# Vector-engine ordering waits in the weight-combination steps of the Strassen up and down projections

A Trainium2 kernel in raw Bass, reviewed for correctness before it was run.

## The reference

~~~python
import math
import jax, jax.numpy as jnp
from jax import lax
import numpy as np
D_MODEL = 2048
BATCH = 1
SEQ = 512
DEPTH = 1
RNN_WIDTH = D_MODEL // 2
RNN_BLOCKS = 16
RNN_BLOCK_DIM = RNN_WIDTH // RNN_BLOCKS
CONV_WIDTH = 4
LRU_C = 8.0
N_HEADS = 8
HEAD_DIM = 128
ATTN_WIDTH = N_HEADS * HEAD_DIM
IDX_HEADS = 16
IDX_DIM = 64
INDEX_TOPK_MAX = 256
Q_BLOCK = 64
D_FF = 4 * D_MODEL
NORM_EPS = 1e-6
SPLITS = (RNN_WIDTH, RNN_WIDTH, ATTN_WIDTH, ATTN_WIDTH, ATTN_WIDTH,
          IDX_HEADS * IDX_DIM, IDX_DIM, IDX_HEADS, D_MODEL, D_MODEL)
D_IN = sum(SPLITS)
SPLIT_OFFSETS = tuple(int(o) for o in np.cumsum(SPLITS)[:-1])
kernel_name = 'hybrid_rglru_dsa_gated_block'
def rms_norm(x, g):
    xf = x.astype(jnp.float32)
    y = xf * lax.rsqrt(jnp.mean(xf * xf, axis=-1, keepdims=True) + NORM_EPS)
    return (y * g.astype(jnp.float32)).astype(x.dtype)
def causal_depthwise_conv(x, w, b):
    S = x.shape[1]
    xp = jnp.pad(x, ((0, 0), (CONV_WIDTH - 1, 0), (0, 0)))
    y = b
    for j in range(CONV_WIDTH):
        y = y + w[j] * xp[:, j:j + S]
    return y
def block_diag_linear(x, w, b):
    B, S, C = x.shape
    xb = x.reshape(B, S, RNN_BLOCKS, RNN_BLOCK_DIM)
    y = jnp.einsum('bsnd,nde->bsne', xb, w).reshape(B, S, C)
    return y + b
def rg_lru(x, w_r, b_r, w_i, b_i, lam):
    xf = x.astype(jnp.float32)
    r = jax.nn.sigmoid(block_diag_linear(xf, w_r.astype(jnp.float32), b_r.astype(jnp.float32)))
    i = jax.nn.sigmoid(block_diag_linear(xf, w_i.astype(jnp.float32), b_i.astype(jnp.float32)))
    log_a = -LRU_C * r * jax.nn.softplus(-lam.astype(jnp.float32))
    a = jnp.exp(log_a)
    mult = jnp.sqrt(-jnp.expm1(2.0 * log_a))
    u = mult * i * xf
    def combine(left, right):
        a1, b1 = left
        a2, b2 = right
        return a1 * a2, a2 * b1 + b2
    _, h = lax.associative_scan(combine, (a, u), axis=1)
    return h.astype(x.dtype)
def dsa_sparse_attention(q, k, v, iq, ik, iw, slopes):
    B, S = q.shape[0], q.shape[1]
    n_keys = S
    topk = min(INDEX_TOPK_MAX, n_keys // 4)
    n_blocks = S // Q_BLOCK
    key_pos = jnp.arange(S, dtype=jnp.int32)
    idx_scale = IDX_DIM ** -0.5
    w_scale = IDX_HEADS ** -0.5
    attn_scale = HEAD_DIM ** -0.5
    def one_block(blk):
        start = blk * Q_BLOCK
        qb = lax.dynamic_slice_in_dim(q, start, Q_BLOCK, axis=1)
        iqb = lax.dynamic_slice_in_dim(iq, start, Q_BLOCK, axis=1)
        iwb = lax.dynamic_slice_in_dim(iw, start, Q_BLOCK, axis=1)
        q_pos = start + jnp.arange(Q_BLOCK, dtype=jnp.int32)
        logits = jnp.einsum('bqhd,bsd->bqhs', iqb, ik).astype(jnp.float32) * idx_scale
        index_score = jnp.einsum('bqhs,bqh->bqs', jax.nn.relu(logits),
                                 iwb.astype(jnp.float32) * w_scale)
        causal = key_pos[None, :] <= q_pos[:, None]
        index_score = jnp.where(causal[None], index_score, -jnp.inf)
        _, sel = lax.top_k(index_score, topk)
        k_sel = jax.vmap(lambda kk, ii: kk[ii])(k, sel)
        v_sel = jax.vmap(lambda vv, ii: vv[ii])(v, sel)
        s = jnp.einsum('bqhd,bqkhd->bhqk', qb, k_sel).astype(jnp.float32) * attn_scale
        dist = (q_pos[None, :, None] - sel).astype(jnp.float32)
        s = s - slopes[None, :, None, None] * dist[:, None]
        valid = sel <= q_pos[None, :, None]
        s = jnp.where(valid[:, None], s, -jnp.inf)
        p = jax.nn.softmax(s, axis=-1).astype(v.dtype)
        o = jnp.einsum('bhqk,bqkhd->bqhd', p, v_sel)
        return o.reshape(B, Q_BLOCK, N_HEADS * HEAD_DIM)
    out = lax.map(one_block, jnp.arange(n_blocks, dtype=jnp.int32))
    return out.transpose(1, 0, 2, 3).reshape(B, S, N_HEADS * HEAD_DIM)
def setup_inputs(seed: int = 0) -> dict:
    key = jax.random.key(seed)
    ks = jax.random.split(key, 20)
    f32 = jnp.float32
    def nrm(k, shape, fan_in):
        return jax.random.normal(k, shape, f32) * (fan_in ** -0.5)
    x = jax.random.normal(ks[0], (BATCH, SEQ, D_MODEL), f32)
    norm_mix_g = 1.0 + 0.02 * jax.random.normal(ks[1], (DEPTH, D_MODEL), f32)
    w_in = nrm(ks[2], (DEPTH, D_MODEL, D_IN), D_MODEL)
    conv_w = nrm(ks[3], (DEPTH, CONV_WIDTH, RNN_WIDTH), CONV_WIDTH)
    conv_b = 0.02 * jax.random.normal(ks[4], (DEPTH, RNN_WIDTH), f32)
    w_rg_r = nrm(ks[5], (DEPTH, RNN_BLOCKS, RNN_BLOCK_DIM, RNN_BLOCK_DIM), RNN_BLOCK_DIM)
    b_rg_r = 0.02 * jax.random.normal(ks[6], (DEPTH, RNN_WIDTH), f32)
    w_rg_i = nrm(ks[7], (DEPTH, RNN_BLOCKS, RNN_BLOCK_DIM, RNN_BLOCK_DIM), RNN_BLOCK_DIM)
    b_rg_i = 0.02 * jax.random.normal(ks[8], (DEPTH, RNN_WIDTH), f32)
    u = jax.random.uniform(ks[9], (DEPTH, RNN_WIDTH), f32, 0.9, 0.999)
    a0 = u ** (1.0 / LRU_C)
    lru_lambda = jnp.log(a0) - jnp.log1p(-a0)
    w_branch_rnn = nrm(ks[10], (DEPTH, RNN_WIDTH, D_MODEL), RNN_WIDTH)
    w_branch_attn = nrm(ks[11], (DEPTH, ATTN_WIDTH, D_MODEL), ATTN_WIDTH)
    w_out = nrm(ks[12], (DEPTH, D_MODEL, D_MODEL), D_MODEL)
    norm_mlp_g = 1.0 + 0.02 * jax.random.normal(ks[13], (DEPTH, D_MODEL), f32)
    w_mlp_up = nrm(ks[14], (DEPTH, D_MODEL, D_FF), D_MODEL)
    w_mlp_down = nrm(ks[15], (DEPTH, D_FF, D_MODEL), D_FF)
    norm_final_g = 1.0 + 0.02 * jax.random.normal(ks[16], (D_MODEL,), f32)
    return {'x': x, 'norm_mix_g': norm_mix_g, 'w_in': w_in, 'conv_w': conv_w,
            'conv_b': conv_b, 'w_rg_r': w_rg_r, 'b_rg_r': b_rg_r, 'w_rg_i': w_rg_i,
            'b_rg_i': b_rg_i, 'lru_lambda': lru_lambda, 'w_branch_rnn': w_branch_rnn,
            'w_branch_attn': w_branch_attn, 'w_out': w_out, 'norm_mlp_g': norm_mlp_g,
            'w_mlp_up': w_mlp_up, 'w_mlp_down': w_mlp_down, 'norm_final_g': norm_final_g}
def reference(x, norm_mix_g, w_in, conv_w, conv_b, w_rg_r, b_rg_r, w_rg_i, b_rg_i,
              lru_lambda, w_branch_rnn, w_branch_attn, w_out, norm_mlp_g,
              w_mlp_up, w_mlp_down, norm_final_g):
    B, S, _ = x.shape
    slopes = 2.0 ** (-8.0 * jnp.arange(1, N_HEADS + 1, dtype=jnp.float32) / N_HEADS)
    h = x
    for l in range(DEPTH):
        u = rms_norm(h, norm_mix_g[l])
        proj = u @ w_in[l]
        (rx, rgate, q, k, v, iq, ik, iw, gate_a, gate_b) = jnp.split(proj, SPLIT_OFFSETS, axis=-1)
        xc = causal_depthwise_conv(rx, conv_w[l], conv_b[l])
        ya = rg_lru(xc, w_rg_r[l], b_rg_r[l], w_rg_i[l], b_rg_i[l], lru_lambda[l]) * jax.nn.gelu(rgate)
        yb = dsa_sparse_attention(q.reshape(B, S, N_HEADS, HEAD_DIM),
                                  k.reshape(B, S, N_HEADS, HEAD_DIM),
                                  v.reshape(B, S, N_HEADS, HEAD_DIM),
                                  iq.reshape(B, S, IDX_HEADS, IDX_DIM), ik, iw, slopes)
        mixed = (jax.nn.sigmoid(gate_a) * (ya @ w_branch_rnn[l])
                 + jax.nn.sigmoid(gate_b) * (yb @ w_branch_attn[l]))
        h = h + mixed @ w_out[l]
        u = rms_norm(h, norm_mlp_g[l])
        h = h + jnp.square(jax.nn.relu(u @ w_mlp_up[l])) @ w_mlp_down[l]
    return rms_norm(h, norm_final_g)
_drawn_inputs = setup_inputs
def setup_inputs(seed=0):
    import zlib
    import numpy as np
    out = dict(_drawn_inputs(seed))
    spreads = {}
    factors = {'b_rg_r': 48.384, 'b_rg_i': 36.994, 'norm_mlp_g': 3.154, 'norm_final_g': 8.465}
    for name, (base, spread) in spreads.items():
        noise = np.random.default_rng([zlib.crc32(name.encode()), seed]).standard_normal(out[name].shape)
        drawn = base * np.exp(spread * noise) if base else spread * noise
        out[name] = __import__('jax').numpy.asarray(drawn.astype(out[name].dtype))
    for name, factor in factors.items():
        out[name] = (out[name] * factor).astype(out[name].dtype)
    return out
~~~

## The kernel before

This version failed with a data race:

~~~text
RaceCondition: Single-core race (core 0)
WRITE(up_a0_116) without proper synchronization with prior op READ(up_a0_116) which is DVE instruction #669, but this WRITE is only synchronized with DVE instructions through #667.
Prior Instruction I-4867 : DVE TensorTensor wait:S[up_hi]>=1 out=[dt.float32r@uwlo0_125_set:[[1024, 128], [1, 1024]]] in=[dt.float32@up_a0_116_set:[[2048, 128], [256, 8], [1, 128]], dt.float32@uwhi0_121_set:[[1024, 128], [1, 1024]]] op=AluOpType.subtract  update:S[up_lo]++1
Current Instruction I-4870 : DVE TensorTensor wait:S[up_add]>=1 out=[dt.float32@up_a0_116_set:[[2048, 128], [256, 8], [1, 128]]] in=[dt.float32@up_e_120_set:[[1024, 128], [1, 1024]], dt.float32@up_b0_118_set+128:[[2048, 128], [256, 8], [1, 128]]] op=AluOpType.add  update:S[up_add]++1
~~~

Parts that the change does not touch are left out, as marked.

~~~python
import numpy as np
import concourse.bass as bass
from concourse import mybir
F32 = mybir.dt.float32
F32R = mybir.dt.float32r
ACT = mybir.ActivationFunctionType
ALU = mybir.AluOpType
AX = mybir.AxisListType
P = 128
S = 512
D = 2048
RNN = D // 2
HEADS = 8
HD = 128
IDX_HEADS = 16
IDX_DIM = 64
D_FF = 4 * D
TOPK = min(256, S // 4)
LRU_C = 8.0
EPS = 1e-6
TT = S // P
KD = D // P
KR = RNN // P
PAD = 4
RXW = S + PAD
C_RX, C_RG, C_Q, C_K, C_V = 0, RNN, 2 * RNN, 3 * RNN, 4 * RNN
C_IQ = 5 * RNN
C_IK = C_IQ + IDX_HEADS * IDX_DIM
C_GA = C_IK + IDX_DIM + IDX_HEADS
C_GB = C_GA + D
IKW = IDX_DIM + IDX_HEADS
U_IQRX = 1
U_RG = U_IQRX + 16
U_GA = U_RG + 8
U_WR = U_GA + 16
U_HD = U_WR + 8
U_GB = U_HD + 24
U_WO = U_GB + 24
U_ML = U_WO + 16
PAIRS = D_FF // 256
KP = KD // 2
GROUPS = PAIRS // 4
B_IQRX = 1
B_RG = B_IQRX + 16
B_GA = B_RG + 8
B_WR = B_GA + 16
B_HD = B_WR + 16
B_GB = B_HD + 24
B_WO = B_GB + 32
B_ML = B_WO + 16
PRODUCTS = ["A11 B11", "S1 T1", "S2 T2", "A12 B21", "S3 T3", "S4 B22", "A22 T4"]
AT = "ACABACA"
A11, S1, S2, A12, S3, S4, A22 = range(7)
NEG = -3.0e38
CHUNK_W = [P * (t + 1) for t in range(TT)]
CHUNK_O = [sum(CHUNK_W[:t]) for t in range(TT)]
PACKED = sum(CHUNK_W)
PR_GMLP, PR_CW, PR_CB, PR_BR, PR_BI, PR_LAM = 0, 16, 48, 56, 64, 72
PR_ROWS = 80
LRU_DVE = ["conv0", "conv1", "conv2", "conv3", "asq", "var", "gated", "u", "scan", "y", "lo"]
LRU_ACT = ["r", "i", "a", "th", "mult", "hi"]
# ... lines 62 to 65 left out
class Semaphores:
    def __init__(self, nc):
        self.x_in = [nc.alloc_semaphore(f"x_in{t}") for t in range(TT)]
        self.gmix_in = nc.alloc_semaphore("gmix_in")
        self.ik_hi = nc.alloc_semaphore("ik_hi")
        self.ik_lo = nc.alloc_semaphore("ik_lo")
        self.iq_hi = nc.alloc_semaphore("iq_hi")
        self.kq_hi = nc.alloc_semaphore("kq_hi")
        self.fin_g = nc.alloc_semaphore("fin_g")
        self.fin_sum = nc.alloc_semaphore("fin_sum")
        self.par_in = nc.alloc_semaphore("par_in")
        self.g_in = nc.alloc_semaphore("g_in")
        self.ikd_in = nc.alloc_semaphore("ikd_in")
        self.bd_in = nc.alloc_semaphore("bd_in")
        self.h_in = nc.alloc_semaphore("h_in")
        self.out_st = nc.alloc_semaphore("out_st")
        self.ident_ok = nc.alloc_semaphore("ident_ok")
        self.zeros_ok = nc.alloc_semaphore("zeros_ok")
        self.mask_ok = nc.alloc_semaphore("mask_ok")
        self.par_t = nc.alloc_semaphore("par_t")
        self.par_ok = nc.alloc_semaphore("par_ok")
        self.lam_step = nc.alloc_semaphore("lam_step")
        self.x_ready = nc.alloc_semaphore("x_ready")
        self.xs_ready = nc.alloc_semaphore("xs_ready")
        self.ss_ready = nc.alloc_semaphore("ss_ready")
        self.rs_ready = nc.alloc_semaphore("rs_ready")
        self.feat_t = nc.alloc_semaphore("feat_t")
        self.feat_hi = nc.alloc_semaphore("feat_hi")
        self.feat_lo = nc.alloc_semaphore("feat_lo")
        self.hi_ready = nc.alloc_semaphore("hi_ready")
        self.lo_ready = nc.alloc_semaphore("lo_ready")
        self.quarter = nc.alloc_semaphore("quarter")
        self.drained = nc.alloc_semaphore("drained")
        self.iwt = nc.alloc_semaphore("iwt")
        self.iw_ok = nc.alloc_semaphore("iw_ok")
        self.idx_mm = nc.alloc_semaphore("idx_mm")
        self.relu_done = nc.alloc_semaphore("relu_done")
        self.acc_done = nc.alloc_semaphore("acc_done")
        self.topk_step = nc.alloc_semaphore("topk_step")
        self.sel_ok = nc.alloc_semaphore("sel_ok")
        self.lru_mm = nc.alloc_semaphore("lru_mm")
        self.lru_v = nc.alloc_semaphore("lru_v")
        self.lru_a = nc.alloc_semaphore("lru_a")
        self.scores_ready = nc.alloc_semaphore("scores_ready")
        self.biased = nc.alloc_semaphore("biased")
        self.negmax = nc.alloc_semaphore("negmax")
        self.exped = nc.alloc_semaphore("exped")
        self.recip = nc.alloc_semaphore("recip")
        self.normed = nc.alloc_semaphore("normed")
        self.p_t = nc.alloc_semaphore("p_t")
        self.pt_done = nc.alloc_semaphore("pt_done")
        self.v_t = nc.alloc_semaphore("v_t")
        self.vt_ok = nc.alloc_semaphore("vt_ok")
        self.av_ready = nc.alloc_semaphore("av_ready")
        self.yb_done = nc.alloc_semaphore("yb_done")
        self.yb_hi = nc.alloc_semaphore("yb_hi")
        self.yb_lo = nc.alloc_semaphore("yb_lo")
        self.mix_ok = nc.alloc_semaphore("mix_ok")
        self.mix_hi = nc.alloc_semaphore("mix_hi")
        self.mix_lo = nc.alloc_semaphore("mix_lo")
        self.h_sp = nc.alloc_semaphore("h_sp")
        self.h_re = nc.alloc_semaphore("h_re")
        self.ss2_ok = nc.alloc_semaphore("ss2_ok")
        self.rs2_ok = nc.alloc_semaphore("rs2_ok")
        self.st_t = nc.alloc_semaphore("st_t")
        self.st_raw = nc.alloc_semaphore("st_raw")
        self.st_add = nc.alloc_semaphore("st_add")
        self.st_hi = nc.alloc_semaphore("st_hi")
        self.st_lo = nc.alloc_semaphore("st_lo")
        self.up_a = [nc.alloc_semaphore(f"up_a{k}") for k in range(2)]
        self.up_b = [nc.alloc_semaphore(f"up_b{k}") for k in range(2)]
        self.up_add = nc.alloc_semaphore("up_add")
        self.up_hi = nc.alloc_semaphore("up_hi")
        self.up_lo = nc.alloc_semaphore("up_lo")
        self.up_mm = nc.alloc_semaphore("up_mm")
        self.up_snap = nc.alloc_semaphore("up_snap")
        self.up_c = nc.alloc_semaphore("up_c")
        self.up_relu = nc.alloc_semaphore("up_relu")
        self.up_sq = nc.alloc_semaphore("up_sq")
        self.hs_add = nc.alloc_semaphore("hs_add")
        self.hs_hi = nc.alloc_semaphore("hs_hi")
        self.hs_lo = nc.alloc_semaphore("hs_lo")
        self.hs_sp = [nc.alloc_semaphore(f"hs_sp{k}") for k in range(2)]
        self.dn_s = [nc.alloc_semaphore(f"dn_s{q}") for q in range(7)]
        self.dn_b11 = [nc.alloc_semaphore(f"dn_b11{k}") for k in range(2)]
        self.dn_b12 = [nc.alloc_semaphore(f"dn_b12{k}") for k in range(2)]
        self.dn_b21 = nc.alloc_semaphore("dn_b21")
        self.dn_b22 = nc.alloc_semaphore("dn_b22")
        self.dn_add = nc.alloc_semaphore("dn_add")
        self.dn_hi = nc.alloc_semaphore("dn_hi")
        self.dn_lo = nc.alloc_semaphore("dn_lo")
        self.dn_mm = nc.alloc_semaphore("dn_mm")
        self.dn_v = nc.alloc_semaphore("dn_v")
        self.dn_a = nc.alloc_semaphore("dn_a")
        self.dn_p = nc.alloc_semaphore("dn_p")
        self.fin_ss = nc.alloc_semaphore("fin_ss")
        self.fin_rs = nc.alloc_semaphore("fin_rs")
        self.fin_ok = nc.alloc_semaphore("fin_ok")
        self.fin_half = nc.alloc_semaphore("fin_half")
        self.raw_in = [nc.alloc_semaphore(f"raw_in{k}") for k in range(2)]
def hybrid_block(nc, x, g_mix, w_in, conv_w, conv_b, w_r, b_r, w_i, b_i, lam, w_br, w_ba, w_out,
                 g_mlp, w_up, w_down, g_fin, out):
    KB = 1024
    BASE = (nc.sbuf_base + 63) // 64 * 64
    def at(name, kb, shape, dt):
        return nc.alloc_sbuf_tensor_at(name, shape, dt, offset=BASE + int(kb * KB))
    raw = [at(f"raw{s}", 8 * s, [P, 2048], F32) for s in range(2)]
    whi = [at(f"whi{s}", 16 + 8 * s, [P, 2048], F32R) for s in range(2)]
# ... lines 174 to 214 left out
    HALF = S // 2
# ... lines 216 to 263 left out
    stream = [nc.alloc_psum_tensor(f"stream{b}", [P, S], F32) for b in range(4)]
    aux = [nc.alloc_psum_tensor(f"aux{b}", [P, S], F32) for b in range(4)]
# ... lines 266 to 274 left out
    hhi_d = nc.dram_tensor("hhi_d", [PAIRS, P, 7, HALF], F32, kind="Internal").ap()
    hlo_d = nc.dram_tensor("hlo_d", [PAIRS, P, 7, HALF], F32, kind="Internal").ap()
    h_d = nc.dram_tensor("h_d", [S, D], F32, kind="Internal").ap().rearrange("(t p) d -> p t d", p=P)
# ... lines 278 to 293 left out
    def up_bank(u, j):
        return bank[4 * (u % 2) + "ABC".index(AT[j])]
    def dn_parts(n, hf):
        c = slice(2 * hf, 2 * hf + 2)
        b11, b12, b21, b22, e = d11[n][:, c], d12[n][:, c], d21[:, c], d22[:, c], dn_e[hf][:]
        return b11, b12, b21, b22, [b11, e, b11, b21, b12, b22, e]
    def dn_bank(n, j, r):
# ... lines 301 to 306 left out
    def _(sp):
        def load(n, slot, dst, src):
            if not isinstance(n, int) or n >= 2:
                sp.wait_ge(s.lo_ready, n - 1)
            sp.dma_start(dst, src).then_inc(raw_in[slot], 16)
# ... lines 312 to 338 left out
        def up_load(i, u, first):
            k = u % 2
            if not first or u >= 2:
                sp.wait_ge(s.up_lo, 7 * i - 7)
            elif u == 0:
                sp.wait_ge(s.lo_ready, U_ML)
# ... lines 345 to 370 left out
        def load22(g, n):
            dn_load(d22, s.dn_b22, (g, n), 1, 1)
        sp.wait_ge(s.up_lo, 7 * 30 + 7)
        load11(0, 0)
        load12(0, 0)
        spill(29, 1)
        sp.wait_ge(s.up_lo, 7 * 31 + 7)
        load22(0, 0)
        load21(0, 0)
# ... lines 380 to 386 left out
        def dn_loads(g, n, last):
            st = 2 * g + n
            sp.wait_ge(s.dn_lo, 14 * st - 14 + 9)
            load21(g, n)
            if not last:
                load11(g + n, 1 - n)
                sp.wait_ge(s.dn_lo, 14 * st - 14 + 10)
                load12(g + n, 1 - n)
            sp.wait_ge(s.dn_lo, 14 * st - 14 + 12)
            load22(g, n)
        dn_loads(0, 1, False)
# ... lines 398 to 495 left out
    def _(act):
# ... lines 497 to 505 left out
        def hi(n, slot, landed, width=2048):
            act.wait_ge(raw_in[slot], 16 * landed)
            if not isinstance(n, int) or n >= 2:
                act.wait_ge(s.quarter, 4 * n - 4)
            nc.scalar.copy(whi[slot][:, 0:width], raw[slot][:, 0:width]).then_inc(s.hi_ready, 1)
# ... lines 511 to 619 left out
        def yb_copy(p, j):
            act.wait_ge(s.av_ready, 2 * p + j + 1)
            dst = yb[:, 2 * p + j] if isinstance(p, int) else yb[:, bass.ds(2 * p + j, 1)].rearrange("p a n -> p (a n)")
            nc.scalar.copy(dst, bank[5 + j][:]).then_inc(s.yb_done, 1)
        def head_hi(p, j, dst, scale):
# ... lines 625 to 692 left out
        def squares(c):
            act.wait_ge(s.drained, B_WO + 4 * c + 4)
            for t in range(TT):
                if c or t:
                    act.wait_ge(s.ss2_ok, 4 * c + t)
                nc.scalar.activation(sqjunk[c // 3][:], h[:, t, 512 * c:512 * c + 512], ACT.Square,
                                     accum_out=sq2[:, t, c:c + 1]).then_inc(s.ss2_ok, 1)
        for i in range(4):
            for j in range(4):
                if i < 3 or j < 3:
                    next_hi(U_WO, 4, i, j)
                if i and j == 1:
# ... lines 705 to 709 left out
        def up_act(g, u, first, hooks=()):
# ... lines 711 to 715 left out
            for j in range(7):
                act.wait_ge(s.up_mm, n + j + 1)
                if j == 1 and not first:
                    act.wait_ge(s.up_c, 3 * i)
                    nc.scalar.copy(snap["U3"][:], a_old).then_inc(s.up_snap, 1)
                if j == 3 and not first:
                    nc.scalar.activation(c21[:], a_old, ACT.Relu).then_inc(s.up_snap, 1)
                if j == 4:
# ... lines 724 to 739 left out
                nc.scalar.copy(uwhi[(7 * u + j) % 4][:], parts[j]).then_inc(s.up_hi, 1)
                if j == 4 and not first:
                    hid_act(g, u)
                if j == 6 and not first:
                    hid_hi(i - 1)
        def hid_act(g, u):
            i = 4 * g + u - 1
            begun = not isinstance(i, int) or i >= 1
            act.wait_ge(s.up_c, 3 * i + 6)
            nc.scalar.activation(up_out[:, :, 0:HALF], up_out[:, :, 0:HALF], ACT.Relu).then_inc(s.up_relu, 1)
# ... lines 750 to 789 left out
        def dn_act(g, n, first, last):
            st = 2 * g + n
            for m in range(14):
                j, hf = m // 2, m % 2
                if first and m < 5:
                    act.wait_ge(s.up_mm, min(4 + 7 * PAIRS, 4 + 7 * PAIRS - 3 + m))
# ... lines 796 to 803 left out
                if first and m == 3:
                    nc.scalar.activation(c21[:], up_bank(3, 0)[:, 0:HALF], ACT.Relu).then_inc(s.up_snap, 1)
                if m == 2 and not first:
                    dn_out(g - 1 + n, 1 - n, 4)
                if m == 4 and not first:
                    dn_out(g - 1 + n, 1 - n, 5)
                if m == 10:
                    dn_out(g, n, 1)
                if m == 12:
                    dn_out(g, n, 2)
                if n == 1 and not last and m in (8, 10, 12):
                    load_sums(g + 1, (m - 8) // 2)
                if n == 0 and not first and m in (0, 2, 4, 6):
                    load_sums(g, m // 2 + 3)
                _, _, _, _, parts = dn_parts(n, hf)
                if j == 0:
                    act.wait_ge(s.dn_b11[n], 16 * g + 16)
# ... lines 821 to 824 left out
                else:
                    act.wait_ge(s.dn_add, 8 * st + {1: 0, 2: 2, 4: 4, 6: 6}[j] + hf + 1)
                nc.scalar.copy(dhi[m % 7][:], parts[j]).then_inc(s.dn_hi, 1)
                if first and m == 3:
# ... lines 829 to 871 left out
    def _(dve):
        V = nc.vector
# ... lines 874 to 1035 left out
                o, n = CHUNK_O[t], CHUNK_W[t]
                dve.wait_ge(s.biased, 4 * H + t + 1)
                V.tensor_reduce(smneg[:, 4 * j + t:4 * j + t + 1], sm[:, j, o:o + n], AX.X, ALU.max,
                                negate=True).then_inc(s.negmax, 1)
        def quotient(H, j):
            dve.wait_ge(s.exped, 4 * H + 4)
            V.reciprocal(sminv[:, 4 * j:4 * j + 4], smsum[:, 4 * j:4 * j + 4]).then_inc(s.recip, 1)
            dve.wait_ge(s.recip, H + 1)
            for t in range(TT):
                o, n = CHUNK_O[t], CHUNK_W[t]
                V.tensor_scalar(sm[:, j, o:o + n], sm[:, j, o:o + n], sminv[:, 4 * j + t:4 * j + t + 1], None,
                                ALU.mult).then_inc(s.normed, 1)
        def kq_lo(p, first, hi_t, lo_t, scale):
            for m in range(2):
                dve.wait_ge(s.kq_hi, first + m + 1 + 4 * p)
                V.scalar_tensor_tensor(out=lo_t[:, m], in0=stream[m][:], scalar=scale,
                                       in1=hi_t[:, m].bitcast(F32), op0=ALU.mult,
                                       op1=ALU.subtract).then_inc(s.drained, 1)
        with dve.Fori(0, 4) as p:
            next_lo(U_HD, 6, p, 0)
            next_lo(U_HD, 6, p, 1)
            kq_lo(p, 0, khi, klo, 1.0)
            next_lo(U_HD, 6, p, 2)
            next_lo(U_HD, 6, p, 3)
            kq_lo(p, 2, qhi, qlo, HD ** -0.5)
            next_lo(U_HD, 6, p, 4)
            soft(2 * p, 0)
            soft(2 * p + 1, 1)
            next_lo(U_HD, 6, p, 5)
            quotient(2 * p, 0)
            quotient(2 * p + 1, 1)
            for m in range(2):
                dve.wait_ge(s.quarter, 4 * (U_HD + 5) + 2 * m + 2 + 24 * p)
                V.tensor_copy(vf[:, m], stream[m][:]).then_inc(s.drained, 1)
        def gate_b(i, first, last):
            for j in range(3):
                next_lo(U_GB, 6, i, j)
            if first:
                dve.wait_ge(s.av_ready, HEADS)
                for c in range(KR):
                    dve.wait_ge(s.yb_hi, c + 1)
                    V.tensor_tensor(yblo[:, c], yb[:, c], ybhi[:, c].bitcast(F32), ALU.subtract).then_inc(s.yb_lo, 1)
            next_lo(U_GB, 6, i, 3)
            next_lo(U_GB, 6, i, 4)
            if last:
                for c in range(KD - 4):
                    dve.wait_ge(s.mix_hi, c + 1)
                    V.tensor_tensor(mlo[:, c], mix[:, c], mhi[:, c].bitcast(F32), ALU.subtract).then_inc(s.mix_lo, 1)
            next_lo(U_GB, 6, i, 5)
            for q in range(4):
                m = mix[:, 4 * i + q] if isinstance(i, int) else \
                    mix[:, bass.ds(4 * i + q, 1)].rearrange("p a n -> p (a n)")
                if q >= 2:
                    dve.wait_ge(s.mix_ok, 4 * i + q - 1)
                dve.wait_ge(s.quarter, 4 * (U_GB + 5) + q + 1 + 24 * i)
                V.tensor_tensor(ga_tmp[:, q % 2], stream[q][:], gb[:, q], ALU.mult).then_inc(s.drained, 1)
                dve.wait_ge(s.drained, B_GB + 4 + q + 1 + 8 * i)
                V.tensor_tensor(m, m, ga_tmp[:, q % 2], ALU.add).then_inc(s.mix_ok, 1)
        gate_b(0, True, False)
        with dve.Fori(1, 3) as i:
            gate_b(i, False, False)
        gate_b(3, False, True)
        for c in range(KD - 4, KD):
            dve.wait_ge(s.mix_hi, c + 1)
            V.tensor_tensor(mlo[:, c], mix[:, c], mhi[:, c].bitcast(F32), ALU.subtract).then_inc(s.mix_lo, 1)
        def sum_adds(k):
            x1 = aux[2 * (k % 2)]
            g = par[:, PR_GMLP + 2 * k:PR_GMLP + 2 * k + 1]
            v = hs[k % 2]
            dve.wait_ge(s.st_raw, 3 * k + 3)
            V.scalar_tensor_tensor(out=v[:, S1], in0=x1[:, HALF:S], scalar=g, in1=v[:, A22], op0=ALU.mult,
                                   op1=ALU.subtract).then_inc(s.st_add, 1)
            V.scalar_tensor_tensor(out=v[:, S3], in0=x1[:, HALF:S], scalar=g, in1=v[:, A11], op0=ALU.mult,
                                   op1=ALU.subtract, reverse1=True).then_inc(s.st_add, 1)
            dve.wait_ge(s.st_add, 4 * k + 1)
            V.tensor_tensor(v[:, S2], v[:, S1], v[:, A11], ALU.subtract).then_inc(s.st_add, 1)
            dve.wait_ge(s.st_add, 4 * k + 3)
            V.tensor_tensor(v[:, S4], v[:, S2], v[:, A12], ALU.add).then_inc(s.st_add, 1)
        def sum_lo(k):
            dve.wait_ge(s.st_hi, k + 1)
            V.tensor_tensor(slo[k][:], hs[k % 2][:], shi[k][:].bitcast(F32), ALU.subtract).then_inc(s.st_lo, 1)
        def out_sums(i):
            dve.wait_ge(s.h_in, 16 * i + 16)
            for t in range(TT):
                v = h[:, t, 512 * i:512 * i + 512]
                dve.wait_ge(s.quarter, 4 * (U_WO + 3) + t + 1 + 16 * i)
                V.tensor_tensor(v, stream[t][:], v, ALU.add).then_inc(s.drained, 1)
        for i in range(4):
            for j in range(4):
                if i < 3 or j < 3:
                    next_lo(U_WO, 4, i, j)
                if i == 3 and j < 3:
                    for k in (2 * j, 2 * j + 1):
                        sum_adds(k)
                        sum_lo(k)
            out_sums(i)
        def up_dve(g, u, first, hooks=()):
            i = 4 * g + u
            n = 7 * i
            b11, b12, b21, b22, parts = up_parts(u)
            loaded = 32 * g + 16 * (u // 2 + 1)
            def add(k, dst, x, y):
                if k:
                    dve.wait_ge(s.up_add, 4 * i + k)
                V.tensor_tensor(dst, x, y, ALU.add).then_inc(s.up_add, 1)
            for j in range(7):
                if j in (0, 2) and not first:
                    hid_out(i - 1, u - 1, j)
                if j == 0:
                    dve.wait_ge(s.up_a[u % 2], loaded)
                    add(0, up_e[:], b11, b12)
                if j == 1:
                    dve.wait_ge(s.up_b[u % 2], loaded)
                    add(1, b11, up_e[:], b22)
                if j == 2:
                    add(2, b12, b12, b22)
                if j == 4:
                    add(3, up_e[:], b11, b21)
                if j < len(hooks):
                    hooks[j]()
                k = (7 * u + j) % 4
                dve.wait_ge(s.up_hi, n + j + 1)
                V.tensor_tensor(uwlo[k][:], parts[j], uwhi[k][:].bitcast(F32), ALU.subtract).then_inc(s.up_lo, 1)
                if j == 6 and not first:
                    hid_lo(i - 1)
        def hid_out(i, u, j):
            if j == 0:
                dve.wait_ge(s.up_mm, 7 * i + 8)
                dve.wait_ge(s.up_snap, 5 * i + 1)
                dve.wait_ge(s.up_sq, 2 * i + 2)
                V.tensor_tensor(up_out[:, 0, 0:HALF], up_bank(u, 3)[:, 0:HALF], snap["P1"][:], ALU.add).then_inc(s.up_c, 1)
            else:
                dve.wait_ge(s.up_mm, 7 * i + 10)
                dve.wait_ge(s.up_snap, 5 * i + 4)
                V.tensor_tensor(up_out[:, 1, 0:HALF], up_bank(u, 5)[:, 0:HALF], snap["U2"][:], ALU.subtract).then_inc(s.up_c, 1)
                V.tensor_tensor(up_out[:, 2, 0:HALF], snap["Q5"][:], snap["U3"][:], ALU.subtract).then_inc(s.up_c, 1)
        def hid_lo(i):
            dve.wait_ge(s.hs_hi, i + 1)
            V.tensor_tensor(hlo[:], hraw[:], hhi[:].bitcast(F32), ALU.subtract).then_inc(s.hs_lo, 1)
        def hook0():
            sum_adds(6)
            sum_adds(7)
        def hook1():
            sum_lo(6)
            sum_lo(7)
        dve.sem_inc(s.up_c, 3)
        dve.wait_ge(s.ss2_ok, 12)
        up_dve(0, 0, True, (hook0, hook1))
        for u in range(1, 4):
            up_dve(0, u, False)
        dve.wait_ge(s.ss2_ok, 16)
        V.tensor_reduce(ss2, sq2, AX.X, ALU.add).then_inc(s.rs2_ok, 1)
        dve.wait_ge(s.rs2_ok, 1)
        V.tensor_scalar(ss2, ss2, 1.0 / D, EPS, ALU.mult, ALU.add).then_inc(s.rs2_ok, 1)
        dve.wait_ge(s.rs2_ok, 2)
        V.reciprocal(rs2, ss2).then_inc(s.rs2_ok, 1)
        dve.wait_ge(s.rs2_ok, 3)
        V.tensor_scalar(nrs2, rs2, -1.0, None, ALU.mult).then_inc(s.rs2_ok, 1)
        with dve.Fori(1, GROUPS) as g:
            for u in range(4):
                up_dve(g, u, False)
        def dn_sum(g, n, j, t):
            scale = nrs2 if j in (2, 4) else rs2
            for r in range(2):
                v = hh[:, t + r, dn_cols(n, 0 if j in (0, 3, 6) else 1)]
                V.scalar_tensor_tensor(out=v, in0=dn_bank(n, j, r)[:], scalar=scale[:, t + r:t + r + 1], in1=v,
                                       op0=ALU.mult, op1=ALU.add).then_inc(s.dn_v, 1)
        def dn_dve(g, n, first):
            st = 2 * g + n
            for m in range(14):
                j, hf = m // 2, m % 2
                b11, b12, b21, b22, parts = dn_parts(n, hf)
                def add(k, dst, x, y):
                    if k:
                        dve.wait_ge(s.dn_add, 8 * st + 2 * k + hf - 1)
                    V.tensor_tensor(dst, x, y, ALU.add).then_inc(s.dn_add, 1)
                if first and m in (0, 2):
                    hid_out(PAIRS - 1, 3, m)
                if m == 0 and not first:
                    dve.wait_ge(s.dn_mm, 14 * st + m + 1)
                    dn_sum(g - 1 + n, 1 - n, 3, 0)
                if m == 6 and not first:
                    dve.wait_ge(s.dn_mm, 14 * st + m + 1)
                    dn_sum(g - 1 + n, 1 - n, 6, 2)
                if m == 8:
                    dve.wait_ge(s.dn_mm, 14 * st + m + 1)
                    if first:
                        dve.wait_ge(s.h_re, 16 * 8)
                    dn_sum(g, n, 0, 0)
                if j == 0:
                    dve.wait_ge(s.dn_b11[n], 16 * g + 16)
                    dve.wait_ge(s.dn_b12[n], 16 * g + 16)
                    if not first or m == 0:
                        add(0, dn_e[hf][:], b11, b12)
                if j == 1:
                    dve.wait_ge(s.dn_b22, 16 * st + 16)
                    add(1, b11, dn_e[hf][:], b22)
                if j == 2:
                    add(2, b12, b12, b22)
                if j == 3:
                    dve.wait_ge(s.dn_b21, 16 * st + 16)
                    add(3, dn_e[hf][:], b11, b21)
                dve.wait_ge(s.dn_hi, 14 * st + m + 1)
                V.tensor_tensor(dlo[m % 7][:], parts[j], dhi[m % 7][:].bitcast(F32), ALU.subtract).then_inc(s.dn_lo, 1)
                if first and m == 1:
                    dve.wait_ge(s.up_mm, 4 + 7 * PAIRS)
                    add(0, dn_e[hf][:], b11, b12)
                if first and m == 4:
                    hid_lo(PAIRS - 1)
        dn_dve(0, 0, True)
        dn_dve(0, 1, False)
        with dve.Fori(1, GROUPS - 1) as g:
            dn_dve(g, 0, False)
            dn_dve(g, 1, False)
        dn_dve(GROUPS - 1, 0, False)
        dn_dve(GROUPS - 1, 1, False)
        def norm(t):
            dve.wait_ge(s.fin_ss, TT + (6 if t < 2 else 8) - (1 - t % 2))
            V.tensor_reduce(ss3[:, t:t + 1], sq3[:, t], AX.X, ALU.add).then_inc(s.fin_sum, 1)
            dve.wait_ge(s.fin_rs, t + 1)
            V.reciprocal(rs3[:, t:t + 1], ss3[:, t:t + 1]).then_inc(s.x_ready, 1)
        def scaled(t):
            dve.wait_ge(s.x_ready, TT + t + 1)
            dve.wait_ge(s.g_in, 16)
            V.scalar_tensor_tensor(out=hh[:, t, 1024:D], in0=hh[:, t, 1024:D], scalar=rs3[:, t:t + 1],
                                   in1=gfin[:, 1024:D], op0=ALU.mult, op1=ALU.mult).then_inc(s.fin_ok, 1)
        end = 7 + 14 * 15
        for j, t in ((3, 0), (4, 2), (5, 0)):
            dve.wait_ge(s.dn_mm, end + 2 * j + 2)
            if j == 4:
                dve.wait_ge(s.dn_p, 2 + 8 * 15 + 4)
            dn_sum(GROUPS - 1, 1, j, t)
        norm(0)
        norm(1)
        scaled(0)
        scaled(1)
        dve.wait_ge(s.dn_mm, end + 14)
        dn_sum(GROUPS - 1, 1, 6, 2)
        norm(2)
        norm(3)
        scaled(2)
        scaled(3)
    @block.tensor
    def _(pe):
        T = nc.tensor
        PE_ONLY = [pe.engine]
        def loop(a, b):
            return nc.Fori(a, b, engines=PE_ONLY, hint_back_edge=True)
        def products(dst, pairs, first, last):
            n = len(pairs)
            for k, (ah, al, bh, bl) in enumerate(pairs):
                T.matmul(dst, ah, bh, start=first and k == 0, stop=False)
                T.matmul(dst, ah, bl, start=False, stop=False)
                ins = T.matmul(dst, al, bh, start=False, stop=last and k == n - 1)
            return ins
        def all_four(d):
            return [d - 4 + m + 1 for m in range(4)]
        def feature_unit(n, slot, hi_t, lo_t, k0, first, last, free):
            pe.wait_ge(s.lo_ready, n + 1)
            wh, wl = four(whi[slot]), four(wlo[slot])
            for m in range(4):
                if first and free is not None:
                    pe.wait_ge(s.drained, free[m])
                c = slice(P * m, P * m + P)
                products(stream[m][:], [(wh[:, k, c], wl[:, k, c], hi_t[k0 + k], lo_t[k0 + k])
                                        for k in range(4)], first, last).then_inc(s.quarter, 1)
                yield m
        def token_unit(n, slot, hi_t, lo_t, k0, first, last, free):
            pe.wait_ge(s.lo_ready, n + 1)
            wh, wl = four(whi[slot]), four(wlo[slot])
            for t in range(TT):
                if first:
                    pe.wait_ge(s.drained, free + t + 1)
                c = slice(P * t, P * t + P)
                products(stream[t][:], [(hi_t[k0 + k][:, c], lo_t[k0 + k][:, c], wh[:, k], wl[:, k])
                                        for k in range(4)], first, last).then_inc(s.quarter, 1)
        def feature_block(base, i, per, off, units, hi_t, lo_t, free, after=()):
            for j in range(units):
                for _ in feature_unit(base + off + j + per * i, (base + off + j) % 2, hi_t, lo_t, 4 * j,
                                      j == 0, j == units - 1, free):
                    pass
                if j < len(after):
                    after[j]()
        def turn_h(k):
            pe.wait_ge(s.drained, B_WO + 4 * (k // 2) + 4)
            if k >= 2:
                pe.wait_ge(s.st_raw, 3 * k - 3)
                pe.wait_ge(s.st_add, 4 * k - 6)
            for c in range(2):
                for t in range(TT):
                    ins = T.transpose(aux[2 * (k % 2) + c][:, P * t:P * t + P],
                                      h[:, t, P * (2 * k + c):P * (2 * k + c) + P], ident[:])
            ins.then_inc(s.st_t, 1)
        pe.sem_inc(s.up_mm, 4)
        pe.sem_inc(s.dn_mm, 7)
        pe.wait_ge(s.ident_ok, 1)
        for t in range(TT):
            pe.wait_ge(s.xs_ready, t + 1)
            for k in range(4):
                if t:
                    pe.wait_ge(s.feat_lo, 4 * (t - 1) + k + 1)
                for c in range(4 * k, 4 * k + 4):
                    ins = T.transpose(aux[k][:, P * (c % 4):P * (c % 4) + P], xt[:, t, P * c:P * c + P], ident[:])
                ins.then_inc(s.feat_t, 1)
        pe.wait_ge(s.par_in, 16 * 6)
        T.transpose(bank[3][:, 0:PR_ROWS], par_rows[:], ident[0:PR_ROWS, 0:PR_ROWS]).then_inc(s.par_t, 1)
        pe.wait_ge(s.lo_ready, 1)
        wh = whi[0][:, 0:KD * IKW].rearrange("p (k n) -> p k n", k=KD)
        wl = wlo[0][:, 0:KD * IKW].rearrange("p (k n) -> p k n", k=KD)
        for half in range(2):
            pe.wait_ge(s.feat_lo, 8 * half + 8)
            c = slice(256 * half, 256 * half + 256)
# ... lines 1348 to 1494 left out
        def up_pe(i, u, first):
# ... lines 1496 to 1498 left out
            for j in range(7):
                k = (7 * u + j) % 4
                pe.wait_ge(s.up_lo, n + j + 1)
                if j in (2, 4, 5, 6):
                    pe.wait_ge(s.up_snap, 5 * i + {2: 1, 4: 3, 5: 2, 6: 4}[j])
                dst = up_bank(u, j)[:, 0:HALF]
                opens = j in (0, 1, 3)
                for q in range(KP):
                    wh, wl, sh, sl = uwhi[k][:, q], uwlo[k][:, q], shi[q][:, j], slo[q][:, j]
                    T.matmul(dst, wh, sh, start=opens and q == 0, stop=False, skip_group_check=not opens)
                    T.matmul(dst, wh, sl, start=False, stop=False, skip_group_check=not opens)
                    ins = T.matmul(dst, wl, sh, start=False, stop=q == KP - 1, skip_group_check=not opens)
                ins.then_inc(s.up_mm, 1)
        for u in range(4):
# ... lines 1513 to 1516 left out
        def dn_pe(g, n, last):
            st = 2 * g + n
            for m in range(14):
                j, hf = m // 2, m % 2
                pe.wait_ge(s.dn_lo, 14 * st + m + 1)
                if hf == 0:
                    pe.wait_ge(s.dn_s[j], 32 * g + 32)
                    if j == 1:
# ... lines 1525 to 1527 left out
                    if j in (4, 5):
                        pe.wait_ge(s.dn_a, 8 + 8 * st + 4)
                    if j == 6 and not last:
                        pe.wait_ge(s.dn_a, 8 + 8 * st + 6)
                    if j == 6 and last:
                        pe.wait_ge(s.dn_v, 6 * st + 6)
                opens = j in (0, 1, 3)
                for r in range(2):
                    dst = dn_bank(n, j, r)[:]
                    for q in range(2):
                        i = 2 * hf + q
                        c = slice(P * r, P * r + P)
                        sh, sl, wh, wl = dshi[j][:, i, c], dslo[j][:, i, c], dhi[m % 7][:, q], dlo[m % 7][:, q]
                        T.matmul(dst, sh, wh, start=opens and i == 0, stop=False, skip_group_check=not opens)
                        T.matmul(dst, sh, wl, start=False, stop=False, skip_group_check=not opens)
                        ins = T.matmul(dst, sl, wh, start=False, stop=i == 3, skip_group_check=not opens)
                ins.then_inc(s.dn_mm, 1)
        dn_pe(0, 0, False)
# ... lines 1546 to 1552 left out
INPUTS = ["x", "norm_mix_g", "w_in", "conv_w", "conv_b", "w_rg_r", "b_rg_r", "w_rg_i", "b_rg_i", "lru_lambda",
          "w_branch_rnn", "w_branch_attn", "w_out", "norm_mlp_g", "w_mlp_up", "w_mlp_down", "norm_final_g"]
def kernel(**inputs):
# ... lines 1556 to 1559 left out
    for name in INPUTS:
        a = np.ascontiguousarray(inputs[name])
        arrays[f"in_{name}"] = a
        args.append(nc.dram_tensor(f"in_{name}", a.shape, F32, kind="ExternalInput").ap())
    args.append(nc.dram_tensor("out", (1, S, D), F32, kind="ExternalOutput").ap())
# ... lines 1565 to 1567 left out
~~~

## The change

The MLP's two projections use a Strassen-Winograd scheme whose weight sums are built in place on the vector engine, so a block such as `b11` or the scratch `up_e` is read by the low-part subtraction and later overwritten by the next sum. The race detector reported that such an overwrite was not ordered after the earlier read on the same engine. The change makes the vector engine wait on its own `up_lo` and `dn_lo` counts before it overwrites `b11` and, the first step's `add(0)` apart, the scratch tile. It does so in both the up loop and the down loop.

~~~diff
--- before.py
+++ after.py
@@ -1142,15 +1142,19 @@
                 if j in (0, 2) and not first:
                     hid_out(i - 1, u - 1, j)
                 if j == 0:
                     dve.wait_ge(s.up_a[u % 2], loaded)
+                    if not isinstance(n, int) or n:
+                        dve.wait_ge(s.up_lo, n)
                     add(0, up_e[:], b11, b12)
                 if j == 1:
                     dve.wait_ge(s.up_b[u % 2], loaded)
+                    dve.wait_ge(s.up_lo, n + 1)
                     add(1, b11, up_e[:], b22)
                 if j == 2:
                     add(2, b12, b12, b22)
                 if j == 4:
+                    dve.wait_ge(s.up_lo, n + 2)
                     add(3, up_e[:], b11, b21)
                 if j < len(hooks):
                     hooks[j]()
                 k = (7 * u + j) % 4
@@ -1224,17 +1228,21 @@
                     dn_sum(g, n, 0, 0)
                 if j == 0:
                     dve.wait_ge(s.dn_b11[n], 16 * g + 16)
                     dve.wait_ge(s.dn_b12[n], 16 * g + 16)
+                    if not first:
+                        dve.wait_ge(s.dn_lo, 14 * st - 14 + 13 + hf)
                     if not first or m == 0:
                         add(0, dn_e[hf][:], b11, b12)
                 if j == 1:
                     dve.wait_ge(s.dn_b22, 16 * st + 16)
+                    dve.wait_ge(s.dn_lo, 14 * st + 1 + hf)
                     add(1, b11, dn_e[hf][:], b22)
                 if j == 2:
                     add(2, b12, b12, b22)
                 if j == 3:
                     dve.wait_ge(s.dn_b21, 16 * st + 16)
+                    dve.wait_ge(s.dn_lo, 14 * st + 3 + hf)
                     add(3, dn_e[hf][:], b11, b21)
                 dve.wait_ge(s.dn_hi, 14 * st + m + 1)
                 V.tensor_tensor(dlo[m % 7][:], parts[j], dhi[m % 7][:].bitcast(F32), ALU.subtract).then_inc(s.dn_lo, 1)
                 if first and m == 1:
~~~

## The check

The check is the build for the chip, then a run in the instruction-level simulator with its race detector on. The run must end, and the outputs must be finite and agree with the reference within bounds. The ways it can end:

A. it passes
B. a data race: two accesses to the same memory (SBUF, PSUM or DRAM) that nothing orders, a PSUM bank conflict among them
C. a semaphore race: a wait that different increments can meet, or an increment or clear that is not ordered with a wait and can change what the wait sees
D. deadlock or hang: instructions wait on each other for ever, whether the build finds the cycle, the simulator stops, or the run times out
E. NaN or inf turns up in an output or on the way
F. wrong values: finite, but they differ from the reference by more than the check allows
G. a read of memory that was never written or still holds another tile's data, or an access out of bounds
H. the build refuses the kernel: no space, an operand or instruction that the hardware rules do not allow, or a check of the builder such as low-precision accumulation
I. the chip stops the program with an error

## The review, before the run

The report shows that the detector treats consecutive vector instructions as unordered unless a wait or an explicit drain orders them. Its phrase "through #667" shows that a sync with one vector compute instruction covers every earlier vector compute instruction. Everything after the second sum of up unit 0 had not yet run under the detector.

**Up loop, parts taken as `[b11, e, b11, b21, b12, b22, e]`, as in `dn_parts`.**
- `add(0)` overwrites `up_e`, last read by the previous unit's j=6 subtraction. `up_lo >= n` with n = 7i covers exactly seven subtractions per earlier unit. At i=0 there is no earlier unit and the wait is skipped.
- `add(1)` overwrites `b11`, read by the j=0 subtraction. `up_lo >= n + 1` is exact and closes the reported race. ScalarE's read is covered by the `up_hi` wait before that subtraction.
- `add(2)` overwrites `b12`, read only by `add(0)`. `up_add >= 4i + 2` covers it.
- `add(3)` overwrites `up_e`, read by the j=1 subtraction. `up_lo >= n + 2` is exact.
- `uwlo[k]` reuse goes through `up_mm`, then ScalarE, then `up_hi`. The two extra `up_mm` and `up_c` seeds are untouched.

**Deadlock and counts.** Every new wait names an increment issued earlier in the same vector stream, so it cannot block forever. Only the vector subtractions shown increment `up_lo` and `dn_lo`, so no competing increment is visible.

**Down loop, steps st >= 1.**
- `add(0)` on `dn_e[hf]` follows the previous step's m = 12+hf subtraction. `14*st - 14 + 13 + hf` is exact.
- `add(1)` on `b11` needs subtraction m = hf. `14*st + 1 + hf` is exact.
- `add(3)` on `dn_e[hf]` needs m = 2+hf. `14*st + 3 + hf` is exact.
- The `dn_add` wait, `8*st + 2*k + hf - 1`, names the same half's previous sum.
- The DMA refills at `dn_lo` +9, +10 and +12 come after the last reads of `d21`, `d11`, `d12` and `d22`.

**Down loop, st = 0: least trusted.** The new guard is `if not first:`, so at m=0 `add(0, dn_e[hf][:], b11, b12)` writes `dn_e[0]` with no wait on earlier subtractions.

The allocations are hidden, but the code suggests heavy overlay. The `load11`/`load12` pair waits for unit 30's subtractions, and `load22`/`load21` wait for unit 31's. ScalarE's first steps wait for `up_mm` 225 to 228, which frees uw slots 0 to 3 in turn. `dn_e[1]` is held until `up_mm >= 4 + 7 * PAIRS`, while `dn_e[0]` is written at once. Both scratch tiles hold 1024 words per partition, the size of `up_e`, so `dn_e[0]` very plausibly sits on `up_e`.

If so, the last reader is unit 31's j=6 subtraction, number 224. The waits before the write are:
- `up_mm >= 7*31 + 8 = 225`. Less the seed of 4 that is 221 products, which proves `up_lo` only through 221 (j=3).
- `up_snap` and `up_sq`, which come from the snapshot and squaring work and show no dependence on the last subtraction.
- `dn_b11[0]` and `dn_b12[0]`, whose DMAs were issued after `up_lo >= 217`.
- `hid_lo(30)`'s `hs_hi` wait, which gives ScalarE's progress and not that subtraction's.

None reaches 224. This would be the same write-after-read on one engine, through two tensor names. A wait on `up_lo >= 7 * PAIRS` would close it. If `dn_e[0]` has its own space, the spot is harmless.

**Other places.** The `hh` accumulations of `dn_sum` appear ordered by `dn_mm`, given a likely `dn_v` wait in the hidden PE lines. Arithmetic, shapes and PSUM flags are unchanged, and no new memory is read. Numerics of the later phases remain unconfirmed by the report.

A 29%, B 57%, C 2%, D 3%, E 1%, F 5%, G 1%, H 1%, I 1%

Forecast: B

## The result

The version failed with a data race.

~~~text
RaceCondition: Single-core race (core 0)
WRITE(dn_e0_158) without proper synchronization with prior op READ(up_e_120) which is DVE instruction #1148, but this WRITE is only synchronized with DVE instructions through #1145.
Prior Instruction I-5325 : DVE TensorTensor wait:S[up_hi]>=R[DVE_tmp_5322] out=[dt.float32r@uwlo3_128_set:[[1024, 128], [1, 1024]]] in=[dt.float32@up_e_120_set:[[1024, 128], [1, 1024]], dt.float32@uwhi3_124_set:[[1024, 128], [1, 1024]]] op=AluOpType.subtract  update:S[up_lo]++1
Current Instruction I-5336 : DVE TensorTensor wait:S[dn_b120]>=16 out=[dt.float32@dn_e0_158_set:[[1024, 128], [1, 1024]]] in=[dt.float32@d11_0_152_set:[[2048, 128], [1, 1024]], dt.float32@d12_0_154_set:[[2048, 128], [1, 1024]]] op=AluOpType.add  update:S[dn_add]++1
~~~

## The repair

A later version passed the same check. Against the failing version:

~~~diff
--- before.py
+++ after.py
@@ -1225,18 +1225,20 @@
                     dve.wait_ge(s.dn_mm, 14 * st + m + 1)
                     if first:
                         dve.wait_ge(s.h_re, 16 * 8)
                     dn_sum(g, n, 0, 0)
                 if j == 0:
                     dve.wait_ge(s.dn_b11[n], 16 * g + 16)
                     dve.wait_ge(s.dn_b12[n], 16 * g + 16)
                     if not first:
                         dve.wait_ge(s.dn_lo, 14 * st - 14 + 13 + hf)
+                    elif m == 0:
+                        dve.wait_ge(s.up_lo, 7 * PAIRS)
                     if not first or m == 0:
                         add(0, dn_e[hf][:], b11, b12)
                 if j == 1:
                     dve.wait_ge(s.dn_b22, 16 * st + 16)
                     dve.wait_ge(s.dn_lo, 14 * st + 1 + hf)
                     add(1, b11, dn_e[hf][:], b22)
                 if j == 2:
                     add(2, b12, b12, b22)
                 if j == 3:
~~~

## Why

**The fault.** In the first down step, `dn_dve(0, 0, True)`, the first weight sum is guarded on the vector engine's own side only for later steps:

```
if not first:
    dve.wait_ge(s.dn_lo, 14 * st - 14 + 13 + hf)
if not first or m == 0:
    add(0, dn_e[hf][:], b11, b12)
```

At `m == 0` with `first` true, no wait on `up_lo` or `dn_lo` in that step precedes the write to `dn_e[0]`. The message pairs WRITE(dn_e0_158) with READ(up_e_120), so the two tiles share memory. The hazard is therefore a write after a read on one engine, through two tensor names.

**Which read.** The two messages' numbers can be joined by counting.
- The first report's prior instruction, the j=0 subtraction of unit 0, is #669.
- The rest of unit 0 issues 11 vector instructions, reaching #680.
- Units 1 to 3 issue 15 each: three in `hid_out`, four sums, seven subtractions and one `hid_lo`. That reaches #725.
- The four `ss2`/`rs2` instructions reach #729.
- Seven trips of four units add 420, reaching #1149.

So #1149 is the last `hid_lo` of the up loop, and #1148 is the j=6 subtraction of unit 31, the 224th increment of `up_lo`. Its output slot agrees: (7*3 + 6) % 4 = 3, which is `uwlo3`. The first `hid_out` of the down step is then #1150, and the racing write is #1151.

**How far the ordering reached.** Back from #1148, #1147 and #1146 are the j=5 and j=4 subtractions, #1145 is `add(3, up_e[:], b11, b21)`, and #1144 is the j=3 subtraction. `hid_out(31, 3, 0)` waits for `up_mm >= 7*31 + 8 = 225`. Less the seed of 4, that is 221 products. The tensor engine started product 221 after `up_lo >= 221`, which is the j=3 subtraction, #1144. The tool credits one more instruction, #1145. A likely route is ScalarE waiting on `up_add` before copying that sum and then raising `up_hi`. No line printed above confirms that route. The `dn_b11[0]` and `dn_b12[0]` DMAs were issued after `up_lo >= 217`, so they add nothing. Nothing reaches #1148.

**The repair.** It adds `elif m == 0: dve.wait_ge(s.up_lo, 7 * PAIRS)`. PAIRS is 32, so the value is 224, exactly the count after #1148. That makes the read complete before the write issues, so it is a real ordering edge that cures the fault. It cannot block for ever, because all 224 increments come earlier in the same vector stream.

`dn_e[1]` needed nothing new. Its sum at `m == 1` already waits for `up_mm >= 4 + 7 * PAIRS`, which is 224 products and so implies `up_lo >= 224`.

The waits added by the reviewed change do not cause this race. The failing run got past the earlier `up_a0` race, and its vector stream through all 32 up units, with the `up_lo` waits. It stopped before any of the new `dn_lo` waits. The later version keeps all of these waits and passes. Whether each one is individually necessary is not settled.

## On a chip

Harm on a chip is not shown. The Trainium skill's page "VectorE: DVE Perf Modes" measures stale data for a same-engine read after write with no semaphore, and says that one intervening vector instruction removes it; this is a write after a read with two instructions between, #1149 and #1150. With the in-order vector queue that the skill's page "DVE: scalar operands, raw-bit mode, write accounting and state across instructions" describes, harm looks unlikely, but nothing above measures this case.

## The review in hindsight

The review was right in letter and in place. The deciding step was "The new guard is `if not first:`, so at m=0 `add(0, dn_e[hf][:], b11, b12)` writes `dn_e[0]` with no wait on earlier subtractions". It followed that by working out that the last reader is subtraction 224 and that no preceding wait reaches it. It also named the wait that the repair adds, `up_lo >= 7 * PAIRS`.

The overlap was inferred, as "`dn_e[0]` very plausibly sits on `up_e`". The inference rested on the thresholds of the first down loads, on ScalarE's first waits, on the equal sizes of the two scratch tiles and on `dn_e[1]` being held until `up_mm >= 4 + 7 * PAIRS` while `dn_e[0]` was not. The tool's pair of names confirms it.

One difference from the tool is not an error. The review put the reach in `up_lo` at "only through 221 (j=3)", which is #1144, and the tool credits #1145, the `add(3)` sum, which raises `up_add` and not `up_lo`. The last subtraction covered is the same in both. The list did not name a path through `up_add` and `up_hi`. The difference does not matter, since both fall short of #1148.

## What to carry to other kernels

When waits are added to cure a race inside a loop, apply the same test at the hand-over between phases, above all in the branch that skips the wait on the first trip. A first write there may land on memory that the previous phase still reads under another tensor name. Count which instruction the existing waits really prove complete: a wait on a consumer's progress need not cover inputs that the consumer had not yet needed by then. If sibling tiles are guarded differently, as `dn_e[1]` and `dn_e[0]` were, find out why.
